# A change to a kernel

A Trainium2 kernel in raw Bass. Each change is traced through the code before it is run; then its result is given, and at the end why.

## The inputs

From the reference program:

~~~python
D_MODEL = 1024
BATCH = 1
SEQ = 1024
DEPTH = 1
MIX_WIDTH = D_MODEL
POOL_WINDOWS = (2, 4, 8, 16)
N_POOL_GROUPS = 4
POOL_WIDTH = D_MODEL // 4
POOL_GROUP = POOL_WIDTH // N_POOL_GROUPS
CONV_WIDTH = D_MODEL // 4
CONV_HEADS = 4
CONV_K = 3
HEAD_DIM = 64
N_Q_HEADS = (D_MODEL // 2) // HEAD_DIM
N_KV_HEADS = 2
GQA_GROUP = N_Q_HEADS // N_KV_HEADS
Q_WIDTH = N_Q_HEADS * HEAD_DIM
KV_WIDTH = N_KV_HEADS * HEAD_DIM
WINDOW = 128
BLOCK = 128
IN_SIZES = (POOL_WIDTH, CONV_WIDTH, CONV_WIDTH, CONV_WIDTH, Q_WIDTH, KV_WIDTH, KV_WIDTH)
IN_WIDTH = POOL_WIDTH + 3 * CONV_WIDTH + Q_WIDTH + 2 * KV_WIDTH
D_FF = 2816
EPS = 1e-6
NEG_INF = -1e30
kernel_name = "hybrid_pool_conv_swa_sink_block"
_drawn_inputs = setup_inputs
def setup_inputs(seed: int = 0) -> dict:
    key = jax.random.key(seed)
    ks = jax.random.split(key, 16)
    f32 = jnp.float32
    def nrm(k, shape, scale):
        return jax.random.normal(k, shape, f32) * scale
    def gain(k, width):
        return 1.0 + 0.1 * jax.random.normal(k, (DEPTH, width), f32)
    return {
        "x": nrm(ks[0], (BATCH, SEQ, D_MODEL), 1.0),
        "norm_mix_pre": gain(ks[1], D_MODEL),
        "w_in": nrm(ks[2], (DEPTH, D_MODEL, IN_WIDTH), D_MODEL ** -0.5),
        "pool_w": nrm(ks[3], (DEPTH, N_POOL_GROUPS, POOL_GROUP, POOL_GROUP), POOL_GROUP ** -0.5),
        "pool_scale": gain(ks[4], POOL_WIDTH),
        "conv_w": nrm(ks[5], (DEPTH, CONV_K, CONV_WIDTH), CONV_K ** -0.5),
        "attn_sinks": nrm(ks[6], (DEPTH, N_Q_HEADS), 0.5),
        "w_o": nrm(ks[7], (DEPTH, MIX_WIDTH, D_MODEL), MIX_WIDTH ** -0.5),
        "norm_mix_post": gain(ks[8], D_MODEL),
        "norm_ffn_pre": gain(ks[9], D_MODEL),
        "ffn_w_up": nrm(ks[10], (DEPTH, D_MODEL, 2 * D_FF), D_MODEL ** -0.5),
        "ffn_conv_w": nrm(ks[11], (DEPTH, CONV_K, 2 * D_FF), CONV_K ** -0.5),
        "ffn_conv_b": nrm(ks[12], (DEPTH, 2 * D_FF), 0.02),
        "ffn_w_down": nrm(ks[13], (DEPTH, D_FF, D_MODEL), D_FF ** -0.5),
        "norm_ffn_post": gain(ks[14], D_MODEL),
    }
def setup_inputs(seed=0):
    import zlib
    import numpy as np
    out = dict(_drawn_inputs(seed))
    spreads = {}
    factors = {'attn_sinks': 8.0, 'ffn_conv_b': 3.532}
    for name, (base, spread) in spreads.items():
        noise = np.random.default_rng([zlib.crc32(name.encode()), seed]).standard_normal(out[name].shape)
        drawn = base * np.exp(spread * noise) if base else spread * noise
        out[name] = __import__('jax').numpy.asarray(drawn.astype(out[name].dtype))
    for name, factor in factors.items():
        out[name] = (out[name] * factor).astype(out[name].dtype)
    return out
~~~

## The kernel

This version passes the check below. Parts that the changes do not touch are left out, as marked.

~~~python
from contextlib import ExitStack
import concourse.bass as bass
import numpy as np
from concourse import mybir
F32 = mybir.dt.float32
F32R = mybir.dt.float32r
U32 = mybir.dt.uint32
ALU = mybir.AluOpType
ACT = mybir.ActivationFunctionType
AX = mybir.AxisListType
P = 128
SEQ = 1024
DM = 1024
KD = DM // P
NT = SEQ // P
HALF = 512
# ... lines 17 to 19 left out
NF = DFF // P
HD = 64
NH = 8
EPS = 1e-6
# ... lines 24 to 27 left out
RAW = 4
SPLIT = 2
W_O0 = NIN
# ... lines 31 to 37 stand in the diff
POOL_SLOT = (8, 10)
TAIL = 4
def build(nc, consts, x, norm_mix_pre, w_in, pool_w, pool_scale, conv_w, attn_sinks, w_o,
          norm_mix_post, norm_ffn_pre, ffn_w_up, ffn_conv_w, ffn_conv_b, ffn_w_down,
          norm_ffn_post, out):
    x2_dram = nc.dram_tensor("x2_dram", (SEQ, DM), F32, kind="Internal").ap()
    x_d, out_d = x[0], out[0]
    w_in_v = w_in[0].rearrange("(k p) c -> p k c", p=P)
    w_up_v = ffn_w_up[0].rearrange("(k p) c -> p k c", p=P)
    NC = consts.shape[1]
    ctx = ExitStack()
    with ctx:
        def alloc(stack, name, shape, dt=F32):
            return stack.enter_context(nc.sbuf_tensor(name, shape, dt))
        def sem(name):
            return ctx.enter_context(nc.semaphore(name))
        wraw = alloc(ctx, "wraw", [P, RAW, DM])
        whi = alloc(ctx, "whi", [P, SPLIT, DM], F32R)
        wlo = alloc(ctx, "wlo", [P, SPLIT, DM], F32R)
        cst = alloc(ctx, "cst", [P, NC])
        par_a = alloc(ctx, "par_a", [P, 4 * NF + 8])
        par_b = alloc(ctx, "par_b", [P, 4 * NF])
        sinks = alloc(ctx, "sinks", [P, NH])
        neg_sinks = alloc(ctx, "neg_sinks", [P, NH])
# ... lines 62 to 80 stand in the diff
        h2.close()
        h3 = ExitStack()
        ff = alloc(h3, "ff", [P, 4, DM])
        w_tail_hi = alloc(h3, "w_tail_hi", [P, TAIL, DM], F32R)
        w_tail_lo = alloc(h3, "w_tail_lo", [P, TAIL, DM], F32R)
        ob = alloc(h3, "ob", [P, 2, DM])
        x2f = alloc(h3, "x2f", [P, 2, DM])
        h3.close()
        h3b = ExitStack()
        a_tail_hi = alloc(h3b, "a_tail_hi", [P, TAIL, HALF], F32R)
        a_tail_lo = alloc(h3b, "a_tail_lo", [P, TAIL, HALF], F32R)
# ... lines 92 to 94 left out
        hhi = alloc(x1, "hhi", [P, NT, KD, P], F32R)
        hlo = alloc(x1, "hlo", [P, NT, KD, P], F32R)
# ... lines 97 to 102 left out
        xb_ = ExitStack()
        s_sb = alloc(xb_, "s_sb", [P, 2, 4, P])
        prob = alloc(xb_, "prob", [P, 2, 4, P])
        pt_cur = alloc(xb_, "pt_cur", [P, 4, P])
        pt_prev = alloc(xb_, "pt_prev", [P, 4, P])
        pool_u = alloc(xb_, "pool_u", [P, PAD + SEQ])
# ... lines 109 to 117 stand in the diff
        mlo = alloc(xc, "mlo", [P, 2, KD, P], F32R)
        xres = alloc(xc, "xres", [P, DM])
        x2b = alloc(xc, "x2b", [P, 2, DM])
# ... lines 121 to 125 left out
        yg = alloc(x2_, "yg", [P, 2, SEQ])
        ahi = alloc(x2_, "ahi", [P, 2, HALF], F32R)
        alo = alloc(x2_, "alo", [P, 2, HALF], F32R)
        x2_.close()
        v_chan = pool_d[:, 1, :]
        ps = ctx.enter_context(nc.psum_tensor("ps", [P, 8, HALF], F32))
        def banks(b, n=2):
            return ps[:, b:b + n, :].rearrange("p b c -> p (b c)")
# ... lines 134 to 141 left out
        def conv_tap(j, c):
            at = 4 * NF + 2 + 2 * j + c
            return par_a[:, at:at + 1]
        def ffn_tap(j, f):
            return par_b[:, bass.ds(f, 1)] if j == 2 else par_a[:, bass.ds(2 * NF * j + f, 1)]
# ... lines 147 to 152 stand in the diff
        gain_out_in = sem("gain_out_in")
        xin_in = [sem(f"xin_in{i}") for i in range(3)]
        xres_in = sem("xres_in")
        landed = [sem(f"w_landed{i}") for i in range(RAW)]
        x2_saved = [sem("x2_saved0"), sem("x2_saved1")]
        x2_in = [sem("x2_in0"), sem("x2_in1")]
        out_saved = [sem("out_saved0"), sem("out_saved1")]
        w_rounded = sem("w_rounded")
        w_split = sem("w_split")
        set_ = sem("small_consts_set")
# ... lines 163 to 168 stand in the diff
        turned = sem("hrow_transposed")
# ... lines 170 to 179 stand in the diff
        s_copied = sem("scores_copied")
        s_masked = sem("scores_masked")
# ... lines 182 to 189 left out
        pool_in = sem("pool_u_ready")
        pool_ready = sem("pool_d_ready")
        pool_mixed = sem("pool_product_done")
        pool_out = sem("pool_out_ready")
        gate_in = sem("g_c_ready")
        conv_v = sem("conv_in_ready")
        conv_y = sem("conv_y_started")
        mix_conv = sem("mix_conv_ready")
        mix_rounded = sem("mix_rounded")
        mix_split = sem("mix_split")
# ... lines 200 to 209 left out
        a_split = sem("act_split")
        down_tok = sem("down_token_tiles")
        tail_done = sem("down_tail_done")
        ff_act = sem("ff_copied_by_scalar")
        ff_dve = sem("ff_copied_by_vector")
        final = sem("out_tile_ready")
# ... lines 216 to 223 stand in the diff
            return (4 + 2 * (i % 2) if i < NT else 2 + 4 * (i % 2)), 2
        def wo_bank(t):
# ... lines 226 to 229 left out
        def _(sp):
# ... lines 231 to 233 left out
            def load_in(n):
                c = IN_ORDER[n]
                buffer_free(n)
                sp.dma_start(wraw[:, n % RAW, :].rearrange("p (k c) -> p k c", k=KD),
                             w_in_v[:, :, c * P:(c + 1) * P]).then_inc(landed[n % RAW], 16)
# ... lines 239 to 243 left out
            def load_up(n, slot, pair, val):
                buffer_free(n)
                sp.dma_start(wraw[:, slot, :].rearrange("p (k c) -> p k c", k=KD),
                             w_up_v[:, :, bass.ds(pair * P + val * DFF, P)])\
                  .then_inc(landed[slot], 16)
            def load_down(n, slot, k):
                buffer_free(n)
                sp.dma_start(wraw[:, slot, :], ffn_w_down[0, bass.ds(k * P, P), :])\
                  .then_inc(landed[slot], 16)
            def load_x(t):
                if t >= 3:
                    sp.wait_ge(hrow_ready, t - 2)
# ... lines 256 to 270 stand in the diff
              .then_inc(gains_mix_in, 16)
            for n in range(6, NIN):
                load_in(n)
            for k in range(KD):
                load_wo(k)
            sp.wait_ge(pv_done, UNITS)
            sp.wait_ge(mix_conv, 3)
# ... lines 278 to 308 left out
            with sp.Fori(0, 4) as it:
                load_down(d1 + NQ + 4 * it, (d1 + NQ) % RAW, NQ + 4 * it)
                sp.wait_ge(final, it + 1)
                sp.dma_start(out_d[bass.ds(it * P, P), :], ob[:, 0, :]).then_inc(out_saved[0], 16)
                sp.dma_start(x2f[:, 0, :], x2_dram[bass.ds(it * P + P, P), :])\
                  .then_inc(x2_in[0], 16)
                for j in range(1, 4):
                    load_down(d1 + NQ + 4 * it + j, (d1 + NQ + j) % RAW, NQ + 4 * it + j)
# ... lines 317 to 340 stand in the diff
                                   ALU.mult, ALU.add).then_inc(ms_ready, 1)
                pool.wait_ge(ms_ready, seen)
                pool.tensor_tensor(rstd[:, i:i + 1], meansq[:, i:i + 1], power[:, :], ALU.pow)\
# ... lines 344 to 349 stand in the diff
            for i in range(NT, 3 * NT):
                root(i, i + 1)
# ... lines 352 to 372 stand in the diff
                act.activation(hi[:, slot, :], wraw[:, base % RAW, :], ACT.Copy)\
                   .then_inc(w_rounded, 1)
            def round_ring(n):
                r = n if n < W_O0 else n - KD
                if r >= SPLIT:
                    act.wait_ge(proj_done, use_of[r - SPLIT] + 1 + (r - SPLIT == NIN - 1))
                round_weight(n, 0, whi, r % SPLIT)
            def square_x(t):
                act.wait_ge(xin_in[t % 3], 16 * (t // 3 + 1))
                if t >= 2:
                    act.wait_ge(turned, t - 1)
                act.activation(hrow_a[:, t % 2, :], xin[:, t % 3, :], ACT.Square,
                               accum_out=sumsq[:, t:t + 1]).then_inc(squared, 1)
            def round_h(i, hi):
# ... lines 387 to 415 stand in the diff
                   .then_inc(s_copied, 1)
            def exps(u):
# ... lines 418 to 420 left out
                for i in range(4):
                    act.activation(prob[:, u % 2, i, :], s_sb[:, u % 2, i, :], ACT.Exp,
                                   bias=small[:, u % 2, 1, i:i + 1], scale=QK_SCALE,
                                   accum_out=small[:, u % 2, 3, i:i + 1])
                act.activation(small[:, u % 2, 4, :], small[:, u % 2, 2, :], ACT.Exp)\
                   .then_inc(expd, 1)
# ... lines 427 to 441 stand in the diff
                    else:
# ... lines 443 to 448 stand in the diff
            def start_conv(c):
                act.wait_ge(conv_v, c + 1)
                act.activation(gate_y[:, :], conv_in[:, :], ACT.Copy,
                               scale=conv_tap(2, c)).then_inc(conv_y, 1)
            act.wait_ge(par_ok, 3)
# ... lines 454 to 464 stand in the diff
                    start_conv(0)
# ... lines 466 to 469 left out
                round_weight(W_O0 + k, 0, wo_hi, k)
# ... lines 471 to 478 stand in the diff
            act.wait_ge(pool_out, 2)
# ... lines 480 to 482 left out
            act.wait_ge(proj_done, ALL_PROJECTED)
# ... lines 484 to 558 left out
            with act.Fori(0, 4) as it:
                for j in range(4):
                    down_step(d1 + 2 + j, it, 2 + 4 * it + j, 1)
                    if j == 0:
                        act.activation(ob[:, 0, :], ff[:, bass.ds(it, 1), :]
                                       .rearrange("p o c -> p (o c)"), ACT.Square,
                                       accum_out=sumsq[:, 3 * NT:3 * NT + 1]).then_inc(squared, 1)
                act.wait_ge(out_saved[0], 16 * it + 16)
            for j in range(TAIL):
# ... lines 568 to 581 stand in the diff
            def finish_step(instruction):
                instruction.then_inc(dve_step, 1)
                steps[0] = steps[0] + 1
                dve.wait_ge(dve_step, steps[0])
# ... lines 586 to 590 left out
            def low_ring(n):
                r = n if n < W_O0 else n - KD
                low_weight(n, 0, whi, wlo, r % SPLIT)
            def norm_x(t):
                if t == 0:
                    dve.wait_ge(gain_in, 16)
                dve.wait_ge(rstd_ready, t + 1)
                dve.scalar_tensor_tensor(hrow_a[:, t % 2, :], xin[:, t % 3, :], rstd[:, t:t + 1],
                                         gain_a[:, :], ALU.mult, ALU.mult)\
                   .then_inc(hrow_ready, 1)
            def low_h(i, hi, lo):
                dve.wait_ge(ht_rounded, i + 1)
                flat = "p k c -> p (k c)"
# ... lines 604 to 643 stand in the diff
                return small[:, u % 2, row, :].rearrange("p (e g) -> p e g", e=2)
            def over_keys(x):
                return x.rearrange("p (h o) -> p h o", o=1).broadcast_to([P, 4, P])
# ... lines 647 to 706 left out
            def conv_step(s):
                c = (s - 2) // 3
                if s % 3 == 0:
                    dve.wait_ge(gate_in, c + 1)
                    dve.tensor_tensor(conv_in[:, :], take(7 + s), gate_y[:, :], ALU.mult)\
                       .then_inc(conv_v, 1)
                if s == 4:
# ... lines 714 to 720 stand in the diff
            def conv_taps(c):
                dve.wait_ge(conv_y, c + 1)
                for j, by in ((1, 1), (0, 2)):
                    finish_step(dve.scalar_tensor_tensor(
                        gate_y[:, by:], conv_in[:, :SEQ - by], conv_tap(j, c), gate_y[:, by:],
# ... lines 726 to 731 stand in the diff
                    else:
# ... lines 733 to 750 left out
            def low_wo(k):
# ... lines 752 to 759 stand in the diff
            for c in range(2):
                dve.wait_ge(proj_done, NIN + 1 + c)
                gate_conv(1, banks(0), slice(4 * c, 4 * c + 4))
# ... lines 763 to 835 left out
            def finish(src, col, seen, slot, x2_seen):
                dve.wait_ge(rstd_ready, seen)
                finish_step(dve.scalar_tensor_tensor(ob[:, slot, :], src, rstd[:, col:col + 1],
                                                   gain_a[:, :], ALU.mult, ALU.mult))
                dve.wait_ge(x2_in[slot], x2_seen)
                dve.tensor_tensor(ob[:, slot, :], ob[:, slot, :], x2f[:, slot, :], ALU.add)\
                   .then_inc(final, 1)
# ... lines 843 to 846 left out
            with dve.Fori(0, 4) as it:
# ... lines 848 to 853 left out
                dve.wait_ge(out_saved[0], 16 * it + 16)
            steps[0] = start + 4
            for j in range(TAIL):
# ... lines 857 to 864 stand in the diff
                pe.matmul(acc, w_hi, x_hi, start=first, stop=False, skip_group_check=looped)
                pe.matmul(acc, w_hi, x_lo, start=False, stop=False, skip_group_check=looped)
                return pe.matmul(acc, w_lo, x_hi, start=False, stop=last,
                                 skip_group_check=looped)
            def turn(i, rows):
                pe.wait_ge(hrow_ready, i + 1)
                b, _ = turn_banks(i)
                for k in range(KD):
                    last = pe.transpose(ps[:, b + k // 4, (k % 4) * P:(k % 4 + 1) * P],
                                        rows[:, k * P:(k + 1) * P], ident)
                last.then_inc(turned, 1)
            def turn_x(t):
# ... lines 877 to 914 stand in the diff
                m = use_of[n]
                set_free(m)
                pe.wait_ge(w_split, n + 1)
                project(m, n, 0)
                project(m, n, 1).then_inc(proj_done, 1)
# ... lines 920 to 924 left out
            last.then_inc(proj_done, 1)
            for n in range(3, SLOT0):
                whole_tile(n)
            def score(u):
                b, kv = UNIT[u]
                if u >= 1:
                    pe.wait_ge(s_masked, u)
# ... lines 932 to 951 stand in the diff
                if u >= 1:
                    pe.wait_ge(p_masked, u)
                for i in range(4):
                    last = pe.transpose(ps[:, 6, i * P:(i + 1) * P], prob[:, u % 2, i, :], ident)
                last.then_inc(p_turned, 1)
# ... lines 957 to 1020 left out
            def turn_x2(t):
# ... lines 1022 to 1025 left out
                else:
                    pe.wait_ge(ht_split, NT + t - 1)
                turn(NT + t, hrow_c[:, :])
            for t in range(NT):
                out_project(t)
# ... lines 1031 to 1037 stand in the diff
            up(0, 0)
            pe.wait_ge(ht_split, 2 * NT - 1)
            pe.wait_ge(w_split, UP0 + 2)
# ... lines 1041 to 1043 left out
            pe.wait_ge(ht_split, 2 * NT)
            up(0, 1).then_inc(up_done, 1)
            up(1, 1).then_inc(up_done, 1)
            for i in range(2, 4):
                pe.wait_ge(w_split, UP0 + i + 1)
                up(i, 0)
                up(i, 1).then_inc(up_done, 1)
            with pe.Fori(0, NF // 2 - 1) as it:
                for j in range(4):
                    pe.wait_ge(w_split, UP0 + 4 * it + 5 + j)
# ... lines 1054 to 1068 stand in the diff
                        pe.wait_ge(w_split, DOWN0 + kk + k + 1)
                        pe.wait_ge(a_split, kk + k + 1)
                        for t in (t0, t0 + 1):
                            if k == 0:
                                banks_free(t)
                            last = down_ring(t, k, first=k == 0)
# ... lines 1075 to 1077 left out
            with pe.Fori(0, (NF - 2) // 4) as it:
                for j in range(4):
                    pe.wait_ge(w_split, DOWN0 + 3 + j + 4 * it)
                    pe.wait_ge(a_split, 3 + j + 4 * it)
                    for t in range(4):
                        down_ring(t, j, last_k=j == 3).then_inc(down_tok, 1)
            down_start(NF, lambda t: pe.wait_ge(ff_dve if t % 2 else ff_act, t // 2 + 1))
            with pe.Fori(0, 4) as it:
                for j in range(4):
                    pe.wait_ge(w_split, DOWN0 + NF + 3 + j + 4 * it)
                    pe.wait_ge(a_split, NF + 3 + j + 4 * it)
# ... lines 1089 to 1101 stand in the diff
def shape_constants():
    at = np.arange(P)
    count = np.zeros((P, 2, PAD), np.float32)
    window = np.zeros((P, 2), np.float32)
    for g, w in enumerate(POOL_WINDOWS):
        rows = slice(HD * (g % 2), HD * (g % 2 + 1))
# ... lines 1108 to 1124 left out
~~~

## The check

Each version is built for the chip and then run in the instruction-level simulator with its race detector on. The run must end, and the outputs must be finite and agree with the reference within bounds. A version can fail by a data race, a semaphore race, a deadlock, NaN or inf, wrong values, a read of memory that it has not written, or a refusal by the build. The simulator fills memory that was never written with NaN and refuses most reads of bytes that still belong to an earlier tile.

## Change 1, to the kernel above

~~~diff
--- before.py
+++ after.py
@@ -31,7 +31,8 @@
 UP0 = W_O0 + KD
 DOWN0 = UP0 + 2 * NF
 IN_ORDER = (12, 13, 8, 9, 10, 11, 0, 1, 4, 6, 2, 5, 7, 3)
-UNIT = [(0, 0), (1, 0), (0, 1), (1, 1)] + [(b, kv) for b in range(2, NT) for kv in range(2)]
+UNIT = [(b, kv) for kv in range(2) for b in range(3)]
+UNIT += [(b, kv) for b in range(3, NT) for kv in range(2)]
 UNITS = len(UNIT)
 SLOT0 = 5
 SLOTS = 2 * (NIN - SLOT0)
@@ -62,19 +63,20 @@
         sumsq = alloc(ctx, "sumsq", [P, 32])
         meansq = alloc(ctx, "meansq", [P, 32])
         rstd = alloc(ctx, "rstd", [P, 32])
+        half_sums = alloc(ctx, "half_sums", [P, 8])
         power = alloc(ctx, "power", [P, 1])
         small = alloc(ctx, "small", [P, 2, 6, 4])
         gain_a = alloc(ctx, "gain_a", [P, DM])
         h1 = ExitStack()
-        qT = alloc(h1, "qT", [P, 4, SEQ])
-        kT = alloc(h1, "kT", [P, 2, SEQ])
-        v_tok = alloc(h1, "v_tok", [P, NT, P])
-        pool_mat = alloc(h1, "pool_mat", [P, 2, P])
-        neg_big = alloc(h1, "neg_big", [P, P])
-        par_rows = alloc(h1, "par_rows", [P, 2, P])
-        h_fill = alloc(h1, "h_fill", [P, 384])
-        mix = alloc(h1, "mix", [P, NT, KD, P])
+        k_hi = alloc(h1, "k_hi", [P, 2, SEQ], F32R)
+        k_lo = alloc(h1, "k_lo", [P, 2, SEQ], F32R)
+        mix_pc = alloc(h1, "mix_pc", [P, NT, 4, P])
+        q_parts = alloc(h1, "q_parts", [P, NT, NH, P], F32R)
         h1.close()
+        h1b = ExitStack()
+        alloc(h1b, "under_mix_att", [P, NT * KD * P])
+        mix_att = alloc(h1b, "mix_att", [P, NT, 2, 4, P])
+        h1b.close()
         h2 = ExitStack()
         h2hi = alloc(h2, "h2hi", [P, NT, KD, P], F32R)
         h2lo = alloc(h2, "h2lo", [P, NT, KD, P], F32R)
@@ -109,9 +111,16 @@
         sum_a = alloc(xb_, "sum_a", [P, PAD + SEQ])
         sum_b = alloc(xb_, "sum_b", [P, PAD + SEQ])
         pool_d = alloc(xb_, "pool_d", [P, 2, SEQ])
-        gate_y = alloc(xb_, "gate_y", [P, SEQ])
-        conv_in = alloc(xb_, "conv_in", [P, SEQ])
+        v_tok = alloc(xb_, "v_tok", [P, NT, P])
+        pool_mat = alloc(xb_, "pool_mat", [P, 2, P])
+        neg_big = alloc(xb_, "neg_big", [P, P])
+        par_rows = alloc(xb_, "par_rows", [P, 2, P])
         xb_.close()
+        xb2 = ExitStack()
+        alloc(xb2, "under_conv", [P, 8 * HALF])
+        gate_y = alloc(xb2, "gate_y", [P, SEQ])
+        conv_in = alloc(xb2, "conv_in", [P, SEQ])
+        xb2.close()
         xc = ExitStack()
         gain_b = alloc(xc, "gain_b", [P, DM])
         mhi = alloc(xc, "mhi", [P, 2, KD, P], F32R)
@@ -147,6 +156,7 @@
         def ffn_bias(f):
             return par_b[:, bass.ds(2 * NF + f, 1)]
         consts_in = sem("consts_in")
+        params_in = sem("params_in")
         pool_w_in = sem("pool_w_in")
         gain_in = sem("gain_pre_in")
         gains_mix_in = sem("gains_mix_in")
@@ -163,6 +173,7 @@
         par_turned = sem("params_transposed")
         par_ok = sem("params_ready")
         squared = sem("squares_summed")
+        halves_added = sem("half_sums_added")
         ms_ready = sem("meansq_ready")
         rstd_ready = sem("rstd_ready")
         hrow_ready = sem("hrow_ready")
@@ -170,10 +181,10 @@
         ht_rounded = sem("ht_rounded")
         ht_split = sem("ht_split")
         proj_done = sem("proj_done")
-        k_half = sem("k_half_copied")
+        k_rounded = sem("k_rounded")
+        q_rounded = sem("q_rounded")
         k_ready = sem("k_ready")
-        q_act = sem("q_copied_by_scalar")
-        q_dve = sem("q_copied_by_vector")
+        q_ready = sem("q_ready")
         v_ready = sem("v_chan_ready")
         vt_ready = sem("v_tok_ready")
         scored = sem("scores_done")
@@ -216,8 +227,8 @@
         dve_step = sem("dve_step")
         block = ctx.enter_context(nc.Block())
         use_of = [n + (n > 2) for n in range(NIN)]
-        taken = [(k_ready, 1), (v_ready, 1), (q_act, 1), (vt_ready, 1), (q_act, 2), (q_dve, 1),
-                 (q_act, 3), (pool_in, 1), (pool_in, 2), (gate_in, 1), (conv_v, 1),
+        taken = [(k_ready, 2), (v_ready, 1), (q_ready, 1), (vt_ready, 1), (q_ready, 2),
+                 (q_ready, 3), (q_ready, 4), (pool_in, 1), (pool_in, 2), (gate_in, 1), (conv_v, 1),
                  (mix_conv, 1), (gate_in, 2), (conv_v, 2)]
         ALL_PROJECTED = NIN + 2
         def turn_banks(i):
@@ -256,15 +267,28 @@
                 sp.dma_start(xin[:, t % 3, :], x_d[t * P:(t + 1) * P, :])\
                   .then_inc(xin_in[t % 3], 16)
             load_x(0)
+            load_x(1)
             sp.dma_start(gain_a[:, :], norm_mix_pre.broadcast_to([P, DM])).then_inc(gain_in, 16)
-            load_x(1)
+            sp.dma_start(cst[:, :], consts).then_inc(consts_in, 16)
+            load_in(0)
             load_x(2)
-            load_in(0)
-            load_x(3)
             load_in(1)
-            for t in range(4, NT):
+            for t in range(3, NT):
                 load_x(t)
-            for n in range(2, 6):
+            for n in range(2, RAW):
+                load_in(n)
+            taps = ffn_conv_w[0].rearrange("j (f p) -> (j f) p", p=P)
+            sp.dma_start(par_rows[0:4 * NF, 0, :], taps[0:4 * NF, :]).then_inc(params_in, 16)
+            sp.dma_start(par_rows[4 * NF:4 * NF + 2, 0, :],
+                         pool_scale[0].rearrange("(i p) -> i p", p=P)).then_inc(params_in, 16)
+            sp.dma_start(par_rows[4 * NF + 2:4 * NF + 8, 0, :],
+                         conv_w[0].rearrange("j (i p) -> (j i) p", p=P)).then_inc(params_in, 16)
+            sp.dma_start(par_rows[0:2 * NF, 1, :], taps[4 * NF:6 * NF, :])\
+              .then_inc(params_in, 16)
+            sp.dma_start(par_rows[2 * NF:4 * NF, 1, :],
+                         ffn_conv_b[0].rearrange("(f p) -> f p", p=P)).then_inc(params_in, 16)
+            sp.dma_start(sinks[:, :], attn_sinks.broadcast_to([P, NH])).then_inc(params_in, 16)
+            for n in range(RAW, 6):
                 load_in(n)
             sp.wait_ge(hrow_ready, NT)
             sp.dma_start(gain_a[:, :], norm_mix_post.broadcast_to([P, DM]))\
@@ -317,24 +341,21 @@
             for t in range(4, NT):
                 if t < NT - 1:
                     if t >= 5:
-                        sp.wait_ge(final, t)
+                        sp.wait_ge(final, 4 + 2 * (t - 4))
                     sp.dma_start(x2f[:, (t + 1) % 2, :], x2_dram[(t + 1) * P:(t + 2) * P, :])\
                       .then_inc(x2_in[(t + 1) % 2], 16)
-                sp.wait_ge(final, t + 1)
-                sp.dma_start(out_d[t * P:(t + 1) * P, :], ob[:, t % 2, :])\
-                  .then_inc(out_saved[t % 2], 16)
-            sp.wait_ge(out_saved[0], 16 * 6)
-            sp.wait_ge(out_saved[1], 16 * 2)
+                for c in range(2):
+                    cols = slice(c * HALF, (c + 1) * HALF)
+                    sp.wait_ge(final, 4 + 2 * (t - 4) + c + 1)
+                    sp.dma_start(out_d[t * P:(t + 1) * P, cols], ob[:, t % 2, cols])\
+                      .then_inc(out_saved[t % 2], 16)
+            sp.wait_ge(out_saved[0], 16 * (4 + 2 * 2))
+            sp.wait_ge(out_saved[1], 16 * 2 * 2)
         @block.gpsimd
         def _(pool):
             pool.memset(power[:, :], -0.5).then_inc(set_, 1)
             pool.memset(neg_big[:, :], NEG).then_inc(set_, 1)
             pool.memset(pool_mat[:, :, :], 0.0).then_inc(set_, 1)
-            pool.wait_ge(set_, 3)
-            for g in range(4):
-                h = HD * (g % 2)
-                pool.dma_start(pool_mat[h:h + HD, g // 2, h:h + HD], pool_w[0, g])\
-                    .then_inc(pool_w_in, 16)
             def root(i, seen):
                 pool.wait_ge(squared, seen)
                 pool.tensor_scalar(meansq[:, i:i + 1], sumsq[:, i:i + 1], 1.0 / DM, EPS,
@@ -344,6 +365,11 @@
                     .then_inc(rstd_ready, 1)
             for i in range(NT):
                 root(i, i + 1)
+            pool.wait_ge(set_, 3)
+            for g in range(4):
+                h = HD * (g % 2)
+                pool.dma_start(pool_mat[h:h + HD, g // 2, h:h + HD], pool_w[0, g])\
+                    .then_inc(pool_w_in, 16)
             pool.wait_ge(ht_split, NT)
             for buf in (pool_u, sum_a, sum_b):
                 pool.memset(buf[:, 0:PAD], 0.0).then_inc(pads, 1)
@@ -352,21 +378,19 @@
             for t in range(4):
                 root(3 * NT, 3 * NT + 1 + t)
             for t in range(4):
-                root(3 * NT + 4 + t, 3 * NT + 5 + t)
+                i = 3 * NT + 4 + t
+                pool.wait_ge(squared, 3 * NT + 4 + 2 * t + 2)
+                pool.tensor_tensor(sumsq[:, i:i + 1], half_sums[:, 2 * t:2 * t + 1],
+                                   half_sums[:, 2 * t + 1:2 * t + 2], ALU.add)\
+                    .then_inc(halves_added, 1)
+                pool.wait_ge(halves_added, t + 1)
+                pool.tensor_scalar(meansq[:, i:i + 1], sumsq[:, i:i + 1], 1.0 / DM, EPS,
+                                   ALU.mult, ALU.add).then_inc(ms_ready, 1)
+                pool.wait_ge(ms_ready, i + 1)
+                pool.tensor_tensor(rstd[:, i:i + 1], meansq[:, i:i + 1], power[:, :], ALU.pow)\
+                    .then_inc(rstd_ready, 1)
         @block.scalar
         def _(act):
-            act.dma_start(cst[:, :], consts).then_inc(consts_in, 16)
-            taps = ffn_conv_w[0].rearrange("j (f p) -> (j f) p", p=P)
-            act.dma_start(par_rows[0:4 * NF, 0, :], taps[0:4 * NF, :]).then_inc(consts_in, 16)
-            act.dma_start(par_rows[4 * NF:4 * NF + 2, 0, :],
-                          pool_scale[0].rearrange("(i p) -> i p", p=P)).then_inc(consts_in, 16)
-            act.dma_start(par_rows[4 * NF + 2:4 * NF + 8, 0, :],
-                          conv_w[0].rearrange("j (i p) -> (j i) p", p=P)).then_inc(consts_in, 16)
-            act.dma_start(par_rows[0:2 * NF, 1, :], taps[4 * NF:6 * NF, :])\
-               .then_inc(consts_in, 16)
-            act.dma_start(par_rows[2 * NF:4 * NF, 1, :],
-                          ffn_conv_b[0].rearrange("(f p) -> f p", p=P)).then_inc(consts_in, 16)
-            act.dma_start(sinks[:, :], attn_sinks.broadcast_to([P, NH])).then_inc(consts_in, 16)
             def round_weight(base, q, hi, slot):
                 n = base + RAW * q
                 act.wait_ge(landed[base % RAW], 16 * (base // RAW + 1 + q))
@@ -387,29 +411,42 @@
                 act.wait_ge(turned, i + 1)
                 act.activation(hi[:, i % NT, :, :].rearrange("p k c -> p (k c)"),
                                banks(*turn_banks(i)), ACT.Copy).then_inc(ht_rounded, 1)
-            for i in range(NT + 2):
-                if i == 3:
-                    round_ring(0)
-                if i == 5:
-                    round_ring(1)
-                if i < NT:
-                    square_x(i)
-                if i >= 2:
-                    round_h(i - 2, hhi)
+            square_x(0)
+            square_x(1)
+            round_h(0, hhi)
+            square_x(2)
+            round_ring(0)
+            round_h(1, hhi)
+            round_ring(1)
+            square_x(3)
+            for t in range(2, NT):
+                round_h(t, hhi)
+                if t + 2 < NT:
+                    square_x(t + 2)
             def take(m):
                 act.wait_ge(proj_done, m + 1)
                 return banks(2 * (m % 2))
             src = take(0)
             for kv in range(2):
-                last = act.activation(kT[0:HD, kv, :], src[kv * HD:(kv + 1) * HD, :], ACT.Copy)
-            last.then_inc(k_half, 1)
+                for e in range(2):
+                    last = act.activation(k_hi[e * HD:(e + 1) * HD, kv, :],
+                                          src[kv * HD:(kv + 1) * HD, :], ACT.Copy)
+                last.then_inc(k_rounded, 1)
             round_ring(2)
             act.activation(v_chan, take(1), ACT.Copy).then_inc(v_ready, 1)
             round_ring(3)
-            act.activation(qT[:, 0, :], take(2), ACT.Copy).then_inc(q_act, 1)
+            def round_q(j):
+                src = take(use_of[2 + j])
+                for e in range(2):
+                    act.activation(q_parts[0:HD, :, 2 * j + e, :],
+                                   src[e * HD:(e + 1) * HD, :]
+                                   .rearrange("p (b c) -> p b c", b=NT), ACT.Copy)\
+                       .then_inc(q_rounded, 1)
+            round_q(0)
             round_ring(4)
-            act.activation(qT[:, 1, :], take(4), ACT.Copy).then_inc(q_act, 1)
+            round_q(1)
             round_ring(5)
+            round_q(2)
             def copy_scores(u):
                 act.wait_ge(scored, u + 1)
                 act.activation(s_sb[:, u % 2, :, :], score_view[:, :, 1, :], ACT.Copy)\
@@ -427,15 +464,15 @@
             def copy_attended(u):
                 act.wait_ge(pv_done, u + 1)
                 b, kv = UNIT[u]
-                act.activation(mix[:, b, 4 + 2 * kv:6 + 2 * kv, :].rearrange("p k c -> p (k c)"),
+                act.activation(mix_att[:, b, kv, 0:2, :].rearrange("p k c -> p (k c)"),
                                ps[:, 7, 0:2 * P], ACT.Copy).then_inc(pv_out, 1)
             def copy_pooled(i):
                 act.wait_ge(pool_mixed, i + 1)
-                act.activation(mix[:, :, i, :], banks(4).rearrange("p (t c) -> p t c", t=NT),
+                act.activation(mix_pc[:, :, i, :], banks(4).rearrange("p (t c) -> p t c", t=NT),
                                ACT.Copy, scale=pool_sc(i)).then_inc(pool_out, 1)
             def evacuate(s):
                 if s < 0:
-                    act.activation(qT[:, 3, :], take(6), ACT.Copy).then_inc(q_act, 1)
+                    round_q(3)
                 elif s < 2:
                     if s == 0:
                         act.wait_ge(pads, 3)
@@ -443,6 +480,8 @@
                         act.wait_ge(pool_ready, 1)
                     act.activation(pool_u[:, PAD:], take(7 + s), ACT.Copy).then_inc(pool_in, 1)
                 elif s % 3 == 2:
+                    if s == 2:
+                        act.wait_ge(pool_ready, 2)
                     if s == 5:
                         act.wait_ge(mix_conv, 1)
                     act.activation(gate_y[:, :], take(7 + s), ACT.Copy).then_inc(gate_in, 1)
@@ -454,11 +493,9 @@
             for u in range(UNITS):
                 if u >= 2:
                     copy_attended(u - 2)
-                if u == 2:
-                    evacuate(-1)
                 copy_scores(u)
                 if u % 2 == 0:
-                    if u > 2:
+                    if u >= 2:
                         evacuate(u // 2 - 2)
                     round_ring(SLOT0 + u // 2 + 1)
                 if u == 11:
@@ -471,8 +508,10 @@
             def round_mix(t):
                 if t >= 2:
                     act.wait_ge(wo_done, t - 1)
-                act.activation(mhi[:, t % 2, :, :], mix[:, t, :, :], ACT.Copy)\
-                   .then_inc(mix_rounded, 1)
+                act.activation(mhi[:, t % 2, 0:4, :], mix_pc[:, t, :, :], ACT.Copy)
+                act.activation(mhi[:, t % 2, 4:8, :].rearrange("p (v k) c -> p v (k c)", v=2),
+                               mix_att[:, t, :, 0:2, :].rearrange("p v k c -> p v (k c)"),
+                               ACT.Copy).then_inc(mix_rounded, 1)
             copy_attended(UNITS - 2)
             start_conv(1)
             act.wait_ge(mix_conv, 2)
@@ -568,14 +607,13 @@
                 round_weight(d1 + NF - TAIL + j, 0, w_tail_hi, j)
                 round_act(NF - TAIL + j, 1, a_tail_hi, j)
             for t in range(4):
-                act.wait_ge(tail_done, t + 1)
-                if t == 2:
-                    act.wait_ge(out_saved[0], 16 * 5)
-                if t == 3:
-                    act.wait_ge(out_saved[1], 16)
-                act.activation(ob[:, t % 2, :], banks(2 * t), ACT.Square,
-                               accum_out=sumsq[:, 3 * NT + 4 + t:3 * NT + 5 + t])\
-                   .then_inc(squared, 1)
+                for c in range(2):
+                    act.wait_ge(tail_done, 2 * t + c + 1)
+                    if t or c:
+                        act.wait_ge(squared, 3 * NT + 4 + 2 * t + c)
+                    act.activation(yg[:, 0, 0:HALF], ps[:, 2 * t + c, :], ACT.Square,
+                                   accum_out=half_sums[:, 2 * t + c:2 * t + c + 1])\
+                       .then_inc(squared, 1)
         @block.vector
         def _(dve):
             steps = [0]
@@ -604,40 +642,55 @@
                 dve.tensor_tensor(lo[:, i % NT, :, :].rearrange(flat), banks(*turn_banks(i)),
                                   hi[:, i % NT, :, :].rearrange(flat), ALU.subtract)\
                    .then_inc(ht_split, 1)
-            for i in range(NT + 2):
-                if i == 3:
-                    low_ring(0)
-                if i == 5:
-                    low_ring(1)
-                if i < NT:
-                    norm_x(i)
-                if i == 1:
-                    dve.wait_ge(consts_in, 16 * 7)
-                    dve.tensor_scalar(neg_sinks[:, :], sinks[:, :], -1.0, None, ALU.mult)\
-                       .then_inc(par_ok, 1)
-                if i == 4:
-                    dve.wait_ge(par_turned, 1)
-                    dve.tensor_copy(par_a[:, :], ps[:, 0, 0:4 * NF + 8]).then_inc(par_ok, 1)
-                    dve.tensor_copy(par_b[:, :], ps[:, 1, 0:4 * NF]).then_inc(par_ok, 1)
-                if i >= 2:
-                    low_h(i - 2, hhi, hlo)
+            norm_x(0)
+            norm_x(1)
+            low_h(0, hhi, hlo)
+            low_ring(0)
+            low_h(1, hhi, hlo)
+            norm_x(2)
+            low_ring(1)
+            norm_x(3)
+            for t in range(2, NT):
+                low_h(t, hhi, hlo)
+                if t + 2 < NT:
+                    norm_x(t + 2)
             def take(m):
                 dve.wait_ge(proj_done, m + 1)
                 return banks(2 * (m % 2))
+            src = take(0)
+            for kv in range(2):
+                dve.wait_ge(k_rounded, kv + 1)
+                for e in range(2):
+                    rows = slice(e * HD, (e + 1) * HD)
+                    last = dve.tensor_tensor(k_lo[rows, kv, :], src[kv * HD:(kv + 1) * HD, :],
+                                             k_hi[rows, kv, :], ALU.subtract)
+                last.then_inc(k_ready, 1)
+            low_ring(2)
+            dve.wait_ge(params_in, 16 * 6)
+            dve.tensor_scalar(neg_sinks[:, :], sinks[:, :], -1.0, None, ALU.mult)\
+               .then_inc(par_ok, 1)
+            dve.wait_ge(par_turned, 1)
+            dve.tensor_copy(par_a[:, :], ps[:, 6, 0:4 * NF + 8]).then_inc(par_ok, 1)
+            dve.tensor_copy(par_b[:, :], ps[:, 7, 0:4 * NF]).then_inc(par_ok, 1)
             dve.wait_ge(par_ok, 3)
             dve.wait_ge(set_, 3)
-            dve.wait_ge(k_half, 1)
-            src = take(0)
-            for kv in range(2):
-                last = dve.tensor_copy(kT[HD:P, kv, :], src[kv * HD:(kv + 1) * HD, :])
-            last.then_inc(k_ready, 1)
-            low_ring(2)
             low_ring(3)
+            def low_q(j):
+                src = take(use_of[2 + j])
+                for e in range(2):
+                    dve.wait_ge(q_rounded, 2 * j + e + 1)
+                    last = dve.tensor_tensor(q_parts[HD:P, :, 2 * j + e, :],
+                                             src[e * HD:(e + 1) * HD, :]
+                                             .rearrange("p (b c) -> p b c", b=NT),
+                                             q_parts[0:HD, :, 2 * j + e, :], ALU.subtract)
+                last.then_inc(q_ready, 1)
+            low_q(0)
             low_ring(4)
             dve.tensor_copy(v_tok[:, :, :].rearrange("p b c -> p (b c)"), take(3))\
                .then_inc(vt_ready, 1)
+            low_q(1)
             low_ring(5)
-            dve.tensor_copy(qT[:, 2, :], take(5)).then_inc(q_dve, 1)
+            low_q(2)
             sink_view = [x[:, :].rearrange("p (v g e) -> p v e g", v=2, g=2)
                          for x in (sinks, neg_sinks)]
             def quad(u, row):
@@ -714,7 +767,7 @@
                     gate_conv(0, take(7 + s), slice(0, NT))
             def gate_conv(c, src, tiles):
                 as_tiles = "p (t c) -> p t c"
-                dve.tensor_tensor(mix[:, tiles, 2 + c, :],
+                dve.tensor_tensor(mix_pc[:, tiles, 2 + c, :],
                                   src.rearrange(as_tiles, t=NT)[:, tiles, :],
                                   gate_y[:, :].rearrange(as_tiles, t=NT)[:, tiles, :], ALU.mult)\
                    .then_inc(mix_conv, 1)
@@ -726,6 +779,8 @@
                         ALU.mult, ALU.add))
             def mixer_work(u):
                 s = u // 2 - 2
+                if u == 2:
+                    low_q(3)
                 if u % 2 == 0 and s >= 0:
                     if s < 2:
                         pool_sums(s)
@@ -752,8 +807,13 @@
                 low_weight(W_O0 + k, 0, wo_hi, wo_lo, k)
             def low_mix(t):
                 dve.wait_ge(mix_rounded, t + 1)
-                dve.tensor_tensor(mlo[:, t % 2, :, :], mix[:, t, :, :], mhi[:, t % 2, :, :],
-                                  ALU.subtract).then_inc(mix_split, 1)
+                dve.tensor_tensor(mlo[:, t % 2, 0:4, :], mix_pc[:, t, :, :],
+                                  mhi[:, t % 2, 0:4, :], ALU.subtract)
+                parts = [m[:, t % 2, 4:8, :].rearrange("p (v k) c -> p v (k c)", v=2)
+                         for m in (mlo, mhi)]
+                dve.tensor_tensor(parts[0], mix_att[:, t, :, 0:2, :]
+                                  .rearrange("p v k c -> p v (k c)"), parts[1], ALU.subtract)\
+                   .then_inc(mix_split, 1)
             conv_step(6)
             mask_probs(UNITS - 1)
             conv_taps(1)
@@ -857,8 +917,24 @@
                 low_weight(d1 + NF - TAIL + j, 0, w_tail_hi, w_tail_lo, j)
                 low_act(NF - TAIL + j, 2 * NF - TAIL + j, 1, a_tail_hi, a_tail_lo, j)
             for t in range(4):
-                i = 3 * NT + 4 + t
-                finish(banks(2 * t), i, i + 1, t % 2, (80, 16, 96, 32)[t])
+                i, slot = 3 * NT + 4 + t, t % 2
+                for c in range(2):
+                    cols = slice(c * HALF, (c + 1) * HALF)
+                    dve.wait_ge(squared, 3 * NT + 4 + 2 * t + c + 1)
+                    if t == 2 and c == 0:
+                        dve.wait_ge(out_saved[0], 16 * 6)
+                    if t == 3 and c == 0:
+                        dve.wait_ge(out_saved[1], 32)
+                    last = dve.tensor_tensor(ob[:, slot, cols], ps[:, 2 * t + c, :],
+                                             gain_a[:, cols], ALU.mult)
+                finish_step(last)
+                dve.wait_ge(rstd_ready, i + 1)
+                dve.wait_ge(x2_in[slot], (80, 16, 96, 32)[t])
+                for c in range(2):
+                    cols = slice(c * HALF, (c + 1) * HALF)
+                    dve.scalar_tensor_tensor(ob[:, slot, cols], ob[:, slot, cols],
+                                             rstd[:, i:i + 1], x2f[:, slot, cols],
+                                             ALU.mult, ALU.add).then_inc(final, 1)
         @block.tensor
         def _(pe):
             def product(acc, w_hi, w_lo, x_hi, x_lo, first, last, looped=False):
@@ -877,38 +953,37 @@
                 if t >= 2:
                     pe.wait_ge(ht_split, t - 1)
                 turn(t, hrow_a[:, t % 2, :])
-            def channels(acc_bank, slot, hi, lo, c, ks=range(KD)):
+            def channels(acc_bank, slot, hi, lo, tiles, ks=range(KD)):
                 acc = ps[:, acc_bank, :].rearrange("p (t c) -> p t c", t=4)
+                acc = acc[:, tiles.start % 4:(tiles.stop - 1) % 4 + 1, :]
                 for k in ks:
                     w = slice(k * P, (k + 1) * P)
                     last = product(acc, whi[:, slot, w], wlo[:, slot, w],
-                                   hi[:, 4 * c:4 * c + 4, k, :], lo[:, 4 * c:4 * c + 4, k, :],
-                                   k == 0, k == KD - 1)
+                                   hi[:, tiles, k, :], lo[:, tiles, k, :], k == 0, k == KD - 1)
                 return last
+            def half_of(c):
+                return slice(4 * c, 4 * c + 4)
             def project(m, n, c, ks=range(KD)):
-                return channels(2 * (m % 2) + c, n % SPLIT, hhi, hlo, c, ks)
-            pe.wait_ge(consts_in, 16 * 7)
-            pe.transpose(ps[:, 0, 0:4 * NF + 8], par_rows[0:4 * NF + 8, 0, :],
+                return channels(2 * (m % 2) + c, n % SPLIT, hhi, hlo, half_of(c), ks)
+            pe.wait_ge(consts_in, 16)
+            turn_x(0)
+            turn_x(1)
+            for pair in range(NT // 2):
+                tiles = slice(2 * pair, 2 * pair + 2)
+                pe.wait_ge(ht_split, 2 * pair + 2)
+                for n in range(2):
+                    if pair == 0:
+                        pe.wait_ge(w_split, n + 1)
+                    last = channels(2 * n + pair // 2, n, hhi, hlo, tiles)
+                    if pair == NT // 2 - 1:
+                        last.then_inc(proj_done, 1)
+                    elif 2 * pair + 2 + n < NT:
+                        turn_x(2 * pair + 2 + n)
+            pe.wait_ge(params_in, 16 * 6)
+            pe.transpose(ps[:, 6, 0:4 * NF + 8], par_rows[0:4 * NF + 8, 0, :],
                          ident[0:4 * NF + 8, 0:4 * NF + 8])
-            pe.transpose(ps[:, 1, 0:4 * NF], par_rows[0:4 * NF, 1, :],
+            pe.transpose(ps[:, 7, 0:4 * NF], par_rows[0:4 * NF, 1, :],
                          ident[0:4 * NF, 0:4 * NF]).then_inc(par_turned, 1)
-            for t in range(4):
-                turn_x(t)
-            pe.wait_ge(par_ok, 3)
-            pe.wait_ge(w_split, 1)
-            pe.wait_ge(ht_split, 4)
-            project(0, 0, 0, range(0, 4))
-            turn_x(4)
-            project(0, 0, 0, range(4, KD))
-            turn_x(5)
-            pe.wait_ge(w_split, 2)
-            project(1, 1, 0, range(0, 4))
-            turn_x(6)
-            turn_x(7)
-            project(1, 1, 0, range(4, KD))
-            pe.wait_ge(ht_split, NT)
-            project(0, 0, 1).then_inc(proj_done, 1)
-            project(1, 1, 1).then_inc(proj_done, 1)
             def set_free(m):
                 pe.wait_ge(*taken[m - 2])
             def whole_tile(n):
@@ -932,20 +1007,19 @@
                 if u - 1 in POOL_SLOT:
                     pe.wait_ge(pool_out, POOL_SLOT.index(u - 1) + 1)
                 if u == 0:
-                    pe.wait_ge(k_ready, 1)
-                    pe.wait_ge(q_act, 2)
-                if u == 2:
-                    pe.wait_ge(q_act, 3)
-                    pe.wait_ge(q_dve, 1)
+                    pe.wait_ge(k_ready, 2)
+                    pe.wait_ge(q_ready, 2)
+                if u == 3:
+                    pe.wait_ge(q_ready, 4)
                 first = max(b - 1, 0)
-                for g in range(2):
-                    for e in range(2):
-                        rows = slice(e * HD, (e + 1) * HD)
+                keys = slice(first * P, (b + 1) * P)
+                for e in range(2):
+                    for g in range(2):
                         at = g * 2 * P + (first - b + 1) * P
-                        last = pe.matmul(ps[:, 4 + e, at:(g + 1) * 2 * P],
-                                         qT[rows, 2 * kv + g, b * P:(b + 1) * P],
-                                         kT[rows, kv, first * P:(b + 1) * P],
-                                         start=True, stop=True)
+                        acc = ps[:, 4 + e, at:(g + 1) * 2 * P]
+                        q = q_parts[:, b, 4 * kv + 2 * g + e, :]
+                        pe.matmul(acc, q, k_hi[:, kv, keys], start=True, stop=False)
+                        last = pe.matmul(acc, q, k_lo[:, kv, keys], start=False, stop=True)
                 last.then_inc(scored, 1)
             def turn_probs(u):
                 pe.wait_ge(p_norm, u + 1)
@@ -1031,7 +1105,7 @@
                 if t >= 1:
                     turn_x2(t - 1)
             def up(i, c, ks=range(KD)):
-                return channels(2 * (i % 4) + c, i % 2, h2hi, h2lo, c, ks)
+                return channels(2 * (i % 4) + c, i % 2, h2hi, h2lo, half_of(c), ks)
             pe.wait_ge(wo_norm, NT - 1)
             pe.wait_ge(ht_split, NT + 4)
             pe.wait_ge(w_split, UP0 + 1)
@@ -1054,15 +1128,13 @@
                     pe.wait_ge(up_freed, 4 * it + j + 1)
                     up(j, 0)
                     up(j, 1).then_inc(up_done, 1)
-            def down(t, slot, a_hi, a_lo, w_hi, w_lo, first, last_k):
-                tok = slice(t * P, (t + 1) * P)
+            def down_ring(t, k, first=False, last_k=False):
+                tok, slot = slice(t * P, (t + 1) * P), k % 2
                 for c in range(2):
                     cols = slice(c * HALF, (c + 1) * HALF)
-                    last = product(ps[:, 2 * t + c, :], a_hi[:, slot, tok], a_lo[:, slot, tok],
-                                   w_hi[:, slot, cols], w_lo[:, slot, cols], first, last_k, True)
+                    last = product(ps[:, 2 * t + c, :], ahi[:, slot, tok], alo[:, slot, tok],
+                                   whi[:, slot, cols], wlo[:, slot, cols], first, last_k, True)
                 return last
-            def down_ring(t, k, first=False, last_k=False):
-                return down(t, k % 2, ahi, alo, whi, wlo, first, last_k)
             def down_start(kk, banks_free):
                 for t0 in (0, 2):
                     for k in range(2):
@@ -1089,13 +1161,17 @@
                     for t in range(4):
                         down_ring(t, j).then_inc(down_tok, 1)
             for t in range(4):
-                for j in range(TAIL):
-                    if t == 0:
-                        pe.wait_ge(w_split, DOWN0 + 2 * NF - TAIL + j + 1)
-                        pe.wait_ge(a_split, 2 * NF - TAIL + j + 1)
-                    last = down(t, j, a_tail_hi, a_tail_lo, w_tail_hi, w_tail_lo, False,
-                                j == TAIL - 1)
-                last.then_inc(tail_done, 1)
+                tok = slice(t * P, (t + 1) * P)
+                for c in range(2):
+                    cols = slice(c * HALF, (c + 1) * HALF)
+                    for j in range(TAIL):
+                        if t == 0 and c == 0:
+                            pe.wait_ge(w_split, DOWN0 + 2 * NF - TAIL + j + 1)
+                            pe.wait_ge(a_split, 2 * NF - TAIL + j + 1)
+                        last = product(ps[:, 2 * t + c, :], a_tail_hi[:, j, tok],
+                                       a_tail_lo[:, j, tok], w_tail_hi[:, j, cols],
+                                       w_tail_lo[:, j, cols], False, j == TAIL - 1, True)
+                    last.then_inc(tail_done, 1)
 _INS = ["x", "norm_mix_pre", "w_in", "pool_w", "pool_scale", "conv_w", "attn_sinks", "w_o",
         "norm_mix_post", "norm_ffn_pre", "ffn_w_up", "ffn_conv_w", "ffn_conv_b", "ffn_w_down",
         "norm_ffn_post"]
~~~

### Trace

**1. Diff by hunk.**
- UNIT: three kv=0 units, then three kv=1 units, then pairs.
- Allocations: `half_sums`; `k_hi`, `k_lo`, `mix_pc`, `q_parts` replace `qT`, `kT`, `mix`; `mix_att` overlays `q_parts`. `v_tok`, `pool_mat`, `neg_big`, `par_rows` move to `xb_`; `gate_y`, `conv_in` go over its middle.
- Semaphores: `params_in`, `halves_added`, `k_rounded`, `q_rounded`, `q_ready`; `taken` rewritten.
- SP: load order, parameter DMAs, half-tile output saves.
- Pool: `set_` wait moved below the roots; half sums added in the tail.
- Scalar/vector: start order, K and Q split, mix split, tail by halves.
- PE: projection by tile pairs, parameters to banks 6 and 7, scores as two products, tail by bank.

**2. h1 bytes.** `k_hi` 0..8192, `k_lo` ..16384, `mix_pc` ..32768, `q_parts` ..65536. `under_mix_att` is 8192 words, so `mix_att` is 32768..65536, exactly over `q_parts`. The total equals `h2hi` plus `h2lo`, and the old h1.

**3. Does `mix_att` destroy live Q?** `copy_attended(u)` writes `mix_att[:, b, kv, 0:2]`, which is `q_parts[:, b, 4kv..4kv+1]`. Unit u alone reads those heads at that b, and `pv_done` u+1 comes from PE after score u. The late `round_q(3)` writes heads 6 and 7; at Act u=2 only unit 0 (heads 0 and 1) has been copied. The first kv=1 unit is u=3, and its score has `pe.wait_ge(q_ready, 4)`. No overlap in time.

**4. h2 over mix.** `h2hi` tile 4 (16384..20480) covers `mix_pc` tiles 0 and 1; tile 7 covers tiles 6 and 7. Tile t is written after out_project(t), which follows `mix_split`, so every covered mix tile is consumed. `h2lo` tile t lies on `mix_att` tile t, consumed likewise.

**5. xb_ overlay.** `pool_u` starts at 12288. `gate_y` is 16384..20480 and `conv_in` ..24576, over the sums buffers and possibly the end of `pool_u` (PAD is not printed). First gate write: `evacuate(2)`, now after `act.wait_ge(pool_ready, 2)`. `conv_in` is written later, behind `gate_in`. In the other direction, xc has `mhi` 4096..12288, `mlo` 12288..20480, `xres` 20480..24576. `mlo` slot 1 meets `gate_y`, but both the last `gate_conv` read and the `mlo` write are vector work, and slot 0 ends at 16384. SP waits `mix_conv` 3 at lines 275-276, after which `xres` may load; the load itself is not printed. `v_tok` starts above 32768, where `x2b` ends.

**6. Start phase.** Act: square 0, 1, round_h 0, square 2, ring 0, round_h 1, ring 1, square 3. PE: turn 0, 1; pair 0 waits `ht_split` 2 and `w_split` 1, then turn 2, then `w_split` 2, then turn 3. `low_ring(1)` follows `norm_x(2)`, which needs square 2, needing `turned` 1 and `load_x(2)`, which has no wait. Square 3 needs `load_x(3)` (hrow_ready 1) and `turned` 2. Middle trip t=4: round_h(4), square 6 waits `turned` 5, supplied by pair 1's last turn (tile 5) at latest. Last: pair 3 waits `ht_split` 8 and raises `proj_done` 1, 2. No cycle.

**7. Pair accumulation.** Pair 1 uses columns 2:4 of bank 0 with `start` at k=0. It clears the bank's written bits, not data, and pair 0's group is already complete, so its values stay (the Trainium skill's PSUM page). Pairs 2 and 3 take banks 1 and 3, columns 0:2 and 2:4. `half_of` gives 0:4 in both halves for `up`.

**8. Parameters.** Six DMAs, waits of 96. Transposes into banks 6 and 7 follow `ht_split` 8, so tile 7's readers are finished. The next writers, turn_probs and pv, sit behind `p_norm`, raised by the vector engine after its `par_a` and `par_b` copies. The vector engine no longer waits on `consts_in`, but `par_turned` comes from PE after that wait, so `cst` is ordered.

**9. `power` on Pool.** `pool.wait_ge(set_, 3)` now stands after the first eight roots. Is the first `pow` reading `power` unordered? Before it stands `pool.wait_ge(ms_ready, seen)`, raised by a `tensor_scalar` queued behind the memset. Each Q7 core works its own 16 partitions, and `power` is written and read on the same ones. The same core finishes its memset share before its `tensor_scalar` share, and completion joins all cores. That orders it.

**10. K and Q split.** K: Act writes both row halves per kv, then `k_rounded`; vector subtracts. During vector kv=0 (partitions 0..63 of banks 0, 1), Act may read partitions 64..127 of them. These are different quadrants, which the skill's PSUM page reports clean. Q behaves the same with e. Each subtraction has one PSUM and one SBUF input, so the SBUF quadrant rule is not touched. `q_parts` stacks hi over lo against `k_hi` in both halves, then `k_lo`: the full product. Head 4kv+2g+e matches tile 2kv+g, half e.

**11. Score groups.** Within bank 4+e, g=0 finishes both products before g=1 starts. For b=0 the span is 128 columns on both sides. `taken[4]` is `q_ready` 2 for m=6, `taken[6]` is `q_ready` 4 for m=8. `low_q(3)` at vector u=2 precedes any need of score 3. The hidden softmax and PE loop bodies are not printed; the old UNIT already mixed b and kv.

**12. Mix split.** `p (v k) c -> p v (k c)` maps 4+2kv+k as before. Both pieces precede the increment on the same FIFO engine.

**13. Tail counts.** `squared` enters at 28. Act (0,1) waits 29, (3,1) waits 35; vector waits 29..36; Pool waits 30, 32, 34, 36. `ms_ready` waits 29..32, columns 28..31 of 32. `tail_done` runs 1..8. `final`: SP waits 5..12; x2f reloads at 6 and 8, when slots 0 and 1 are read. `out_saved[0]`: 64 after the loop, 96 after t=0's halves, 128 at the end; `out_saved[1]`: 32, then 64. All match. `finish_step(last)` keeps one step per tile.

**14. Tail memory.** Act's scratch is `yg[:, 0, 0:HALF]`, apart from `ahi` and `alo`; successive writes are separated by the `squared` wait. Vector reads bank 2t+c only after Act's square of it. `ob` slots are guarded at 96 and 32.

**15. Weighing.** No printed line gives a fault. The riskiest new access is `mix_att` over `q_parts`, closed by `act.wait_ge(pv_done, u + 1)` with the per-unit head layout; next is `gate_y` over the sums, closed by `pool_ready` 2. Residual risk lies in same-bank reads in different quadrants and in unprinted loops. The forecast is that the version passes.

Verdict before the run: it passes the check (chance of passing: 80 in 100).

### Result

The version passed the check.

## Why change 1 passed

A near version failed with a data race:

~~~text
RaceCondition: Single-core race (core 0)
READ(gate_y) without proper synchronization with prior op WRITE(mlo) which is DVE instruction #214, but this READ is only synchronized with DVE instructions through #212.
Prior Instruction I-1740 : DVE TensorTensor out=[dt.float32r@mlo_set+512:[[2048, 128], [1, 512]]] in=[dt.float32@mix_att_set:[[8192, 128], [512, 2], [1, 256]], dt.float32r@mhi_set+512:[[2048, 128], [1, 512]]] op=AluOpType.subtract  update:S[mix_split]++1
[cut]
~~~

From that version to this one:

~~~diff
--- before.py
+++ after.py
@@ -118,5 +118,5 @@
         xb_.close()
         xb2 = ExitStack()
-        alloc(xb2, "under_conv", [P, 6 * HALF])
+        alloc(xb2, "under_conv", [P, 8 * HALF])
         gate_y = alloc(xb2, "gate_y", [P, SEQ])
         conv_in = alloc(xb2, "conv_in", [P, SEQ])
~~~

The place most likely to break is `gate_y` under `mlo`. In the `xc` stack `gain_b` takes 0..4096 bytes, `mhi` ..12288, `mlo` slot 0 ..16384, slot 1 ..20480. With `alloc(xb2, "under_conv", [P, 8 * HALF])`, `gate_y` is 16384..20480: slot 1 only.

With `6 * HALF` it was 12288..16384, exactly slot 0. The message's write, `mlo_set+512` with 512 elements, is slot 0, k 4..7, bytes 14336..16384: the second subtraction of a `low_mix` on tile 0, since its `mix_att` input starts at offset 0. The message does not name the reader. Likely it is the second `gate_conv(1, banks(0), slice(4 * c, 4 * c + 4))`: `act.wait_ge(mix_conv, 2)` lets tile 0 be rounded after the first half, so `low_mix(0)` can come before the second half's read. The `gate_y` values would then already be overwritten, so a wait alone would not restore them (not run).

The larger pad lets slot 0 be filled while `gate_y` is still needed. Slot 1 must follow the last read; that order stands in left-out lines, and the run found no race there.

The message reports a read that is synchronized with vector instructions only through #212, short of the overlapping write #214. If the reader is a vector instruction, as is likely, the checker wants a same-engine read ordered after the overlapping write, not merely queued. The Trainium skill's VectorE page likewise says the DRAIN does not make a same-engine read-after-write safe.

On a chip. No chip run of this version is shown, and a pass in the simulator leaves that open.

The trace in hindsight. The forecast was right. Step 5 was decisive: it placed `mlo` 12288..20480 and noted that "slot 0 ends at 16384". Its closing reason, that both accesses "are vector work", is true but does not say which comes first, and the near version's race may well be between two vector instructions. It never asked whether `low_mix(0)` runs before the second `gate_conv(1, ...)`, and for slot 1 it rests on left-out lines. Step 15 did not rank this overlap among the riskiest.

Step 6 is false in "supplied by pair 1's last turn (tile 5)": `turned` 5 comes from tile 4, pair 1's first turn. Step 5 misplaces the SP wait: by the listing's numbering `sp.wait_ge(mix_conv, 3)` is line 277, after `sp.wait_ge(pv_done, UNITS)` at 276, not "lines 275-276".

The pass settles for the simulator the different-quadrant bank reads of step 10 and the unprinted loop bodies of step 11.

To carry over. When buffers of separate stacks share bytes, compute the overlap slot by slot and check for each slot whether its first write comes after the last read of the old buffer; both being on one engine does not settle it.
